# A change to a kernel

A Trainium2 kernel in Tile. Each change is traced through the code before it is run; then its result is given, and at the end why.

## The inputs

From the reference program:

~~~python
D_MODEL = 1024
BATCH = 1
SEQ = 256
DEPTH = 1
DEC_BATCH = 1
DEC_SEQ = 2048
PAST_LEN = 512
GRID_W = 64
EXPAND = 2
D_MIX = EXPAND * D_MODEL
D_SSD = D_MIX // 2
D_CONF = D_MIX - D_SSD
SSD_HEAD_DIM = 64
SSD_HEADS = D_SSD // SSD_HEAD_DIM
SSD_GROUPS = 2
HEADS_PER_GROUP = SSD_HEADS // SSD_GROUPS
D_STATE = 128
SSD_CONV_W = 5
SSD_CONV_CH = D_SSD + 2 * SSD_GROUPS * D_STATE
CHUNK = 128
N_DIR = 2
CONF_CONV_W = 31
EPS = 1e-6
I_Z = D_SSD
I_XBC = I_Z + SSD_CONV_CH
I_DT = I_XBC + N_DIR * SSD_HEADS
I_GA = I_DT + D_CONF
I_GB = I_GA + D_CONF
IN_COLS = I_GB + D_CONF
kernel_name = "hybrid_ssd_conformer_diffusion_step"
_drawn_inputs = setup_inputs
def setup_inputs(seed: int = 0) -> dict:
    key = jax.random.key(seed)
    ks = jax.random.split(key, 24)
    f32 = jnp.float32
    nrm = lambda k, shape, s: jax.random.normal(k, shape, f32) * s
    dt0 = jnp.exp(jax.random.uniform(ks[12], (DEPTH, N_DIR, SSD_HEADS), f32,
                                     np.log(1e-3).astype(np.float32), np.log(1e-1).astype(np.float32)))
    return {
        "x_prompt": nrm(ks[0], (BATCH, SEQ, D_MODEL), 1.0),
        "x_sample": nrm(ks[1], (DEC_BATCH, DEC_SEQ, D_MODEL), 1.0),
        "state_ssd": nrm(ks[2], (DEC_BATCH, DEPTH, N_DIR, SSD_HEADS, SSD_HEAD_DIM, D_STATE), 0.1),
        "c": nrm(ks[3], (DEC_BATCH, D_MODEL), 1.0),
        "c_ctx": nrm(ks[4], (D_MODEL,), 1.0),
        "w_mod": nrm(ks[5], (DEPTH, D_MODEL, 3 * D_MODEL), 0.2 * D_MODEL ** -0.5),
        "b_mod": nrm(ks[6], (DEPTH, 3 * D_MODEL), 0.02),
        "g_pre": 1.0 + nrm(ks[7], (DEPTH, D_MODEL), 0.1),
        "g_post": 1.0 + nrm(ks[8], (DEPTH, D_MODEL), 0.1),
        "w_in": nrm(ks[9], (DEPTH, D_MODEL, IN_COLS), D_MODEL ** -0.5),
        "ssd_conv_w": nrm(ks[10], (DEPTH, SSD_CONV_W, SSD_CONV_CH), SSD_CONV_W ** -0.5),
        "ssd_conv_b": nrm(ks[11], (DEPTH, SSD_CONV_CH), 0.01),
        "ssd_a_log": jnp.log(jax.random.uniform(ks[13], (DEPTH, N_DIR, SSD_HEADS), f32, 1.0, 16.0)),
        "ssd_dt_bias": dt0 + jnp.log(-jnp.expm1(-dt0)),
        "ssd_d": 1.0 + nrm(ks[14], (DEPTH, SSD_HEADS), 0.1),
        "ssd_norm_g": 1.0 + nrm(ks[15], (DEPTH, D_SSD), 0.1),
        "conf_conv_w": nrm(ks[16], (DEPTH, CONF_CONV_W, D_CONF), CONF_CONV_W ** -0.5),
        "conf_conv_b": nrm(ks[17], (DEPTH, D_CONF), 0.01),
        "conf_ln_g": 1.0 + nrm(ks[18], (DEPTH, D_CONF), 0.1),
        "conf_ln_b": nrm(ks[19], (DEPTH, D_CONF), 0.01),
        "w_out": nrm(ks[20], (DEPTH, D_MIX, D_MODEL), D_MIX ** -0.5),
    }
def setup_inputs(seed=0):
    import zlib
    import numpy as np
    out = dict(_drawn_inputs(seed))
    spreads = {}
    factors = {'state_ssd': 8.0,
     'g_post': 5.111,
     'ssd_conv_b': 3.146,
     'ssd_d': 7.882,
     'ssd_norm_g': 5.106,
     'conf_conv_b': 8.0,
     'conf_ln_g': 8.0,
     'conf_ln_b': 64.0}
    for name, (base, spread) in spreads.items():
        noise = np.random.default_rng([zlib.crc32(name.encode()), seed]).standard_normal(out[name].shape)
        drawn = base * np.exp(spread * noise) if base else spread * noise
        out[name] = __import__('jax').numpy.asarray(drawn.astype(out[name].dtype))
    for name, factor in factors.items():
        out[name] = (out[name] * factor).astype(out[name].dtype)
    return out
~~~

## The kernel

This version passes the check below. Parts that the changes do not touch are left out, as marked.

~~~python
from contextlib import ExitStack
import concourse.bass as bass
import concourse.tile as tile
from concourse import mybir
from concourse.masks import make_identity
from concourse._compat import with_exitstack
F32 = mybir.dt.float32
F32R = mybir.dt.float32r
BF16 = mybir.dt.bfloat16
AF = mybir.ActivationFunctionType
ALU = mybir.AluOpType
MUL, ADD, SUB, MAX, MIN = ALU.mult, ALU.add, ALU.subtract, ALU.max, ALU.min
PSUM = bass.MemoryType.PSUM
DRAM = bass.MemoryType.DRAM
P = 128
D = 1024
KT = D // P
NH = 16
HD = 64
NT = 18
NCTX = 2
LAT = 2048
EPS = 1e-6
HTILES = 9
BLK = 3
BN = BLK * P
NK1 = 6
Z0, XBC0, DT0, GA0, GB0, GS0 = 0, 1024, 2560, 2592, 3616, 4640
NCT = 12
# ... lines 30 to 35 left out
NEG = -1.0e30
LN_FLOOR = 2.0611536181902037e-09
def merge(a, na, b, nb):
    steps, x, y = [], 0, 0
    for _ in range(na + nb):
        if y * na >= x * nb and x < na or y >= nb:
            steps.append(a)
            x += 1
        else:
            steps.append(b)
            y += 1
# ... lines 47 to 53 stand in the diff
    nc = tc.nc
    V, S, G, T, DMA = nc.vector, nc.scalar, nc.gpsimd, nc.tensor, nc.sync
    const = ctx.enter_context(tc.tile_pool(name="const", bufs=1))
    psp = ctx.enter_context(tc.tile_pool(name="psum", bufs=1, space=PSUM))
    drp = ctx.enter_context(tc.tile_pool(name="dram", bufs=1, space=DRAM))
    def bank(tag, name):
        return psp.tile([P, 512], F32, tag=tag, name=name, bufs=4)
    def dram(name, shape):
        return drp.tile(shape, F32, tag=name, name=name)
    XB = [dram(f"xb{h}", [NCT * P, n]) for h, n in ((0, N1), (1, N2))]
    HALO = dram("halo", [NCT, P, 130])
    ZS = [dram(f"zs{h}", [D, HTILES * P]) for h in range(2)]
    GL = [dram(f"gl{j}", [P, NT * P]) for j in range(KT)]
    GS = [dram(f"gs{h}", [D, HTILES * P]) for h in range(2)]
    CVC = dram("cvc", [NCTX * P, D])
    CVL = dram("cvl", [LAT, D])
    YP = [dram(f"yp{i}", [P, D]) for i in range(NT)]
    ST = [dram(f"st{i}", [P, D]) for i in range(NT)]
# ... lines 72 to 74 left out
    def xb_slice(i, c0, n):
        h = 0 if i < 8 else 1
        off = i * P if i < 2 else (258 + (i - 2) * P if i < 8 else (i - 8) * P)
# ... lines 78 to 81 left out
    ident = const.tile([P, P], F32, name="ident")
# ... lines 83 to 87 left out
    ones = const.tile([P, P], F32, name="ones")
# ... lines 89 to 91 left out
    SH = const.tile([P, 2, KT], F32, name="SH")
    lnq = const.tile([P, 4, KT], F32, name="lnq")
# ... lines 94 to 97 left out
    b3 = lambda t: t.rearrange("p (h c) -> p h c", c=HD)
    bh = lambda t: t.unsqueeze(2).to_broadcast([P, 8, HD])
    def rstd_of(pool, ms, name):
        r = pool.tile([P, 1], F32, tag="rstd", name=name, bufs=4)
        G.tensor_tensor(r, ms, nhalf, ALU.pow)
        return r
# ... lines 104 to 109 left out
    def state_out(d, Ssrc, pool, tag, bufs):
        for g in range(2):
            ps = bank("ss", f"so{d}{g}")
            for c in range(4):
                T.transpose(ps[:, c * P:(c + 1) * P], Ssrc[g][:, c * P:(c + 1) * P], ident)
            so = pool.tile([P, 512], F32, tag=tag, name=f"son{d}{g}", bufs=bufs)
# ... lines 116 to 123 stand in the diff
            for c in range(4):
                T.transpose(ps[:, c * P:(c + 1) * P], st[:, 4 * g + c, :], ident)
            S.copy(Sdst[g], ps)
    ph_h = ExitStack()
    hp = ph_h.enter_context(tc.tile_pool(name="hp", bufs=1, side="right"))
    wp = ph_h.enter_context(tc.tile_pool(name="wp", bufs=1, side="right"))
    evp = ph_h.enter_context(tc.tile_pool(name="evp", bufs=1, side="right"))
    ph_a = ExitStack()
    pa = ph_a.enter_context(tc.tile_pool(name="pa", bufs=1))
    ph_c = ExitStack()
    cp = ph_c.enter_context(tc.tile_pool(name="cp", bufs=1, side="right"))
    def ev(name):
        return evp.tile([P, BN], F32, tag="ev", name=name, bufs=4)
    def big(name):
        return cp.tile([P, D], F32, tag="x4", name=name, bufs=2)
    def slab(name):
        return cp.tile([P, 1284], F32, tag="c5", name=name, bufs=4)
    rw = pa.tile([P, 64], F32, name="rw")
    DMA.dma_start(rw, rows[0:64].partition_broadcast(P))
    dcol = pa.tile([P, 8], F32, name="dcol")
# ... lines 144 to 146 left out
    nega = pa.tile([P, 32], F32, name="nega")
# ... lines 148 to 151 left out
    G.affine_select(triu, ones, pattern=[[1, P]], compare_op=ALU.is_ge, fill=0.0, base=0, channel_multiplier=-1)
    G.affine_select(tril, ones, pattern=[[-1, P]], compare_op=ALU.is_ge, fill=0.0, base=0, channel_multiplier=1)
# ... lines 154 to 157 left out
    wdt = pa.tile([P, KT, 32], F32, name="wdt")
    DMA.dma_start(wdt, w_in[:, DT0:DT0 + 32].rearrange("(k p) n -> p k n", p=P))
    DT = pa.tile([P, HTILES, 32], F32, name="DT")
    WB = pa.tile([P, NT, 32], F32, name="WB")
    WS = pa.tile([P, NT, 32], F32, name="WS")
    eTf = pa.tile([P, NT, NH], F32, name="eTf")
    Sf = [pa.tile([P, 512], F32, name=f"Sf{g}") for g in range(2)]
    sc = pa.tile([P, 2, 8], F32, name="sc")
    csl = cv[:, C_C:C_C + 16].rearrange("p (a k) -> p a k", k=8)
    S.activation(sc, csl, AF.Tanh, scale=0.5)
    V.tensor_scalar(sc, sc, 0.5, 0.5, MUL, ADD)
    V.tensor_tensor(sc, sc, csl, MUL)
    mps = [bank("mm", f"mps{n}") for n in range(4)]
    for k in range(KT):
        wm = [hp.tile([P, D], F32, tag=f"h{k % 3}{'ab'[n]}", name=f"wm{k}_{n}") for n in range(2)]
        for n in range(2):
            DMA.dma_start(wm[n], w_mod[k * P:(k + 1) * P, n * D:(n + 1) * D])
        for n in range(4):
            T.matmul(mps[n][0:2, :], sc[:, :, k], wm[n // 2][:, (n % 2) * 512:(n % 2 + 1) * 512],
                     start=(k == 0), stop=(k == KT - 1))
    mcol = bank("ss", "mcol")
    for q in range(16):
        m = ev(f"mr{q}")[0:2, :P]
        (V.tensor_copy if q % 2 else S.copy)(m, mps[q // 4][0:2, (q % 4) * P:(q % 4 + 1) * P])
        T.transpose(mcol[:, 2 * q:2 * q + 2], m, ident[0:2, 0:2])
    mc = mcol[:, 0:32].rearrange("p (s k a) -> p s a k", s=2, k=8)
    V.tensor_tensor(SH, mc[:, 0], cv[:, C_BSH:C_BSH + 8].unsqueeze(1).to_broadcast([P, 2, 8]), ADD)
# ... lines 185 to 194 stand in the diff
            DMA.dma_start(xt, xa[i * P:(i + 1) * P, :])
            junk = cp.tile([P, D], BF16, tag="junk", name=f"xj{i}", bufs=1)
# ... lines 197 to 225 stand in the diff
        for u in range(2):
            ks = slice(4 * u, 4 * u + 4)
            wr = wp.tile([P, 4, P], F32, tag="wr", name=f"wr{c0}_{len(wcols)}{u}", bufs=3)
            DMA.dma_start(wr, w_in[u * 512:(u + 1) * 512, c0:c0 + P].rearrange("(k p) n -> p k n", p=P))
            S.copy(wh[:, ks, :], wr)
            G.tensor_tensor(wl[:, ks, :], wr, wh[:, ks, :].bitcast(F32), SUB)
        return wh, wl
    wcols = []
    for half in range(2):
        wcols += [XBC0 + ct * P for ct in range(NCT)]
        for j in range(8):
            wcols += [GB0 + j * P, GA0 + j * P]
        wcols += [Z0 + j * P for j in range(8)] + [GS0 + j * P for j in range(8)]
    wq = []
    def next_w():
        while len(wq) < 3 and wcols:
            wq.append(load_w(wcols.pop(0)))
        return wq.pop(0)
    def mm_cm(ps, w, h):
        wh, wl = w
        hh, hl = h
        for k in range(KT):
# ... lines 248 to 265 stand in the diff
        V.tensor_tensor(s2, s, s, MUL)
        V.tensor_scalar(q, s2, 1.0 / 15.0, None, MUL)
        for m in (13, 11, 9, 7, 5, 3):
            V.scalar_tensor_tensor(q, q, 1.0 / m, s2, ADD, MUL)
        V.scalar_tensor_tensor(q, q, 1.0, s, ADD, MUL)
# ... lines 271 to 277 stand in the diff
        yield
        pc = bank("ss", f"pc{half}")
# ... lines 280 to 296 stand in the diff
            T.transpose(pl[:w, 0:P], lcf[:, a * P:a * P + w], ident)
            lr = ev(f"lr{half}{a}")
            V.tensor_copy(lr[:w, 0:P], pl[:w, 0:P])
            S.activation(lr[:w, P:2 * P], pl[:w, 0:P], AF.Exp)
# ... lines 301 to 307 stand in the diff
            G.memset(raw[:, 0:2], 0.0)
            G.memset(raw[:, 258:260], 0.0)
        else:
            DMA.dma_start(raw[:, 0:130], HALO[ct])
# ... lines 312 to 363 stand in the diff
            wg = big(f"wg{k}")
            DMA.dma_start(wg, w_mod[k * P:(k + 1) * P, 2 * D:3 * D])
            for a in range(2):
                if k == 0:
                    V.tensor_scalar(acc[a][:, :D], wg, sc[:, a, 0:1], None, MUL)
                else:
                    V.scalar_tensor_tensor(acc[a][:, :D], wg, sc[:, a, k:k + 1], acc[a][:, :D], MUL, ADD)
            yield
        br = [slab("bgr0")[0:1, :D], slab("bgr1")[0:1, :D]]
        DMA.dma_start(br[0], bg_row)
        DMA.dma_start(br[1], gp_row)
        for a in range(2):
            for n in range(2):
                ps = bank("ss", f"gp{a}{n}")
                cs = slice(n * 512, (n + 1) * 512)
                T.matmul(ps[0:1, :], ones[:, 0:1], acc[a][:, cs], start=True, stop=True)
                o = big(f"gr{a}{n}")[0:1, :512]
                V.tensor_tensor(o, ps[0:1, :], br[0][:, cs], ADD)
                V.tensor_tensor(o, o, br[1][:, cs], MUL)
                DMA.dma_start(GGD[a:a + 1, cs], o)
        yield
    def ctx_conv(j):
        g = big(f"cg{j}")
        G.memset(g[:, 0:15], 0.0)
        G.memset(g[:, 271:286], 0.0)
        DMA.dma_start(g[:, 15:271], GL[j][:, 0:256])
        yield
        acc = g[:, 512:768]
        w0 = C_CONFW + j * CW
        V.tensor_scalar(acc, g[:, 0:256], cv[:, w0:w0 + 1], cfb2[:, j:j + 1], MUL, ADD)
        for t in range(1, CW):
            V.scalar_tensor_tensor(acc, g[:, t:t + 256], cv[:, w0 + t:w0 + t + 1], acc, MUL, ADD)
            if t % 6 == 0:
                yield
        ps = bank("ss", f"cps{j}")
        for t in range(2):
            T.transpose(ps[:, t * P:(t + 1) * P], acc[:, t * P:(t + 1) * P], ident)
        o = g[:, 768:1024]
        S.mul(o, ps[:, :256], 0.5)
        DMA.dma_start(CVC[:, j * P:(j + 1) * P].rearrange("(t p) c -> p t c", p=P),
                      o.rearrange("p (t c) -> p t c", c=P))
        yield
    def lat_conv(j, lp, kbuf):
# ... lines 407 to 418 left out
        def expand(u):
            kt = kbuf[u % 2]
            for c4 in range(4):
                rs = slice(c4 * 32, (c4 + 1) * 32)
# ... lines 423 to 430 left out
        for u in range(4):
            kt = kbuf[u % 2]
            ps = bank("ss", f"cp{j}_{u}")
            for q in range(4):
                for h in range(2):
                    T.matmul(ps[h * 64:(h + 1) * 64, q * P:(q + 1) * P], x[:, h * 16 + u * 4 + q, :], kt[:, h * 4 + q, :],
# ... lines 437 to 439 left out
            yield
            V.scalar_tensor_tensor(vt[:, ::-1, u * 16:(u + 1) * 16].rearrange("p r c -> p c r"),
                                   ps.rearrange("p (c r) -> p c r", r=32), 0.5,
                                   cbb[:, u * 16:(u + 1) * 16].unsqueeze(2).to_broadcast([P, 16, 32]), MUL, ADD)
# ... lines 444 to 446 left out
        yield
    def pass_a(i):
        half, il = i // HTILES, i % HTILES
        xT = pa.tile([P, 8, P], F32, tag="xT", name=f"xT{i}", bufs=1)
        DMA.dma_start(xT, xb_slice(i, 0, 8))
        bc = pa.tile([P, 4, P], F32, tag="bc", name=f"bc{i}", bufs=2)
        DMA.dma_start(bc, xb_slice(i, 8, 4))
        el = None
        if i != 0:
            el = pa.tile([P, 8, P], F32, tag="el", name=f"el{i}", bufs=1)
            decay_rows(el, i, 0)
# ... lines 458 to 474 stand in the diff
        def mix(g, hq):
# ... lines 476 to 494 stand in the diff
            for t in range(4):
                h = hq * 4 + t
# ... lines 497 to 524 stand in the diff
            G.tensor_tensor(yg[g], xT[:, 4 * g:4 * g + 4, :],
                            dcol[:, 4 * g:4 * g + 4].unsqueeze(2).to_broadcast([P, 4, P]), MUL)
        def close(g):
            y = yg[g]
            V.tensor_tensor(y, y, py[g].rearrange("p (q l) -> p q l", l=P), ADD)
            if i != 0:
                G.tensor_tensor(y, y, po[g], ADD)
            DMA.dma_start(YP[i][:, g * 512:(g + 1) * 512], y.rearrange("p q l -> p (q l)"))
        load_lb(0, 0)
        yield
        pb = bank("ss", f"pb{i}")
        for g in range(2):
# ... lines 537 to 577 stand in the diff
        for a, _ in enumerate(blocks):
            want = min(total, -(-total * (a + 1) // n))
            while done < want:
                next(side[done], None)
                done += 1
        while done < total:
            next(side[done], None)
            done += 1
# ... lines 586 to 632 stand in the diff
    wo1 = ph_1.enter_context(tc.tile_pool(name="wo1", bufs=1))
    p1 = ph_1.enter_context(tc.tile_pool(name="p1", bufs=1))
    WH, WL = {}, {}
    def load_wo(k, pool, stage):
        wl = pool.tile([P, D], F32R, name=f"wol{k}", tag=f"wol{k}")
        wh = pool.tile([P, D], F32R, name=f"woh{k}", tag=f"woh{k}")
        wr = stage(k)
        DMA.dma_start(wr, w_out[k * P:(k + 1) * P, :])
        if k < 8:
            g = cv[:, C_NORMG + k:C_NORMG + k + 1]
            S.activation(wh, wr, AF.Copy, scale=g)
            V.scalar_tensor_tensor(wl, wr, g, wh.bitcast(F32), MUL, SUB)
        else:
            S.copy(wh, wr)
            V.tensor_tensor(wl, wr, wh.bitcast(F32), SUB)
        WH[k], WL[k] = wh, wl
    y8 = lambda t: t.rearrange("p (q l) -> p q l", l=P)
    Sb = [p1.tile([P, 512], F32, name=f"Sb{g}") for g in range(2)]
    def ytile(name):
        return p1.tile([P, 8, P], F32, tag="y", name=name, bufs=2)
    def ssd_pre(i, first):
        ct = p1.tile([P, 2, P], F32, tag="ct", name=f"ct{i}", bufs=1)
        DMA.dma_start(ct, xb_slice(i, 10, 2))
        y = ytile(f"y{i}")
        DMA.dma_start(y.rearrange("p q l -> p (q l)"), YP[i])
        z = p1.tile([P, 8, P], F32, tag="z", name=f"z{i}", bufs=1)
        DMA.dma_start(z, chan_slice(ZS, i))
        if not first:
            el = p1.tile([P, 8, P], F32, tag="el", name=f"elb{i}", bufs=1)
            decay_rows(el, i, 1)
        for g in range(2):
            gs = slice(4 * g, 4 * g + 4)
            st = p1.tile([P, 512], F32, tag="st", name=f"stl{i}{g}", bufs=1)
            DMA.dma_start(st, ST[i][:, g * 512:(g + 1) * 512])
            if not first:
                po = bank("ss", f"qo{i}{g}")
                for q in range(4):
                    T.matmul(po[:, q * P:(q + 1) * P], Sb[g][:, q * P:(q + 1) * P], ct[:, g, :], start=True, stop=True)
                V.tensor_tensor(el[:, gs, :], el[:, gs, :], y8(po), MUL)
                V.tensor_tensor(y[:, gs, :], y[:, gs, :], el[:, gs, :], ADD)
                G.tensor_tensor(b3(Sb[g]), b3(Sb[g]), bh(eTb[:, i, g * 8:(g + 1) * 8]), MUL)
                G.tensor_tensor(Sb[g], Sb[g], st, ADD)
            else:
                V.tensor_copy(Sb[g], st)
        V.tensor_tensor(y, y, z, MUL)
        S.activation(z, y, AF.Square)
        G.tensor_tensor(z[:, 0:4, :], z[:, 0:4, :], z[:, 4:8, :], ADD)
        G.tensor_tensor(z[:, 0:2, :], z[:, 0:2, :], z[:, 2:4, :], ADD)
        G.tensor_tensor(z[:, 0, :], z[:, 0, :], z[:, 1, :], ADD)
        return y, z
    def ssd_norm(i, yz):
        y, z = yz
        pm = bank("ss", f"pm{i}")
        T.matmul(pm[:, 0:1], z[:, 0, :], ones[:, 0:1], start=True, stop=True)
        ms = p1.tile([P, 1], F32, tag="ms", name=f"yms{i}", bufs=2)
        V.tensor_scalar(ms, pm[:, 0:1], 1.0 / D, 4.0 * EPS, MUL, ADD)
        r = rstd_of(p1, ms, f"yr{i}")
        return y, r, pm
    def ssd_scale(i, yrp):
        y, r, pm = yrp
        T.matmul(pm[:, P:2 * P], r.to_broadcast([P, P]), ident, start=True, stop=True)
# ... lines 694 to 711 stand in the diff
    for k in range(NK1, 16):
        load_wo(k, wo2, lambda k: p2.tile([P, D], F32, tag=("o", "xr")[k % 2], name=f"wst{k}", bufs=1))
    gg = {}
    def load_gg(a):
# ... lines 716 to 718 left out
    def conf_pre(i):
        n = p2.tile([P, D], F32, tag="cn", name=f"cn{i}", bufs=1)
        DMA.dma_start(n, CVC[i * P:(i + 1) * P, :] if i < 2 else CVL[(i - 2) * P:(i - 1) * P, :])
        bs = p2.tile([P, 12], F32, tag="bs", name=f"bs{i}", bufs=2)
        for h in range(2):
            V.bn_stats(bs[:, 6 * h:6 * h + 6], n[:, h * 512:(h + 1) * 512])
        mv = p2.tile([P, 2], F32, tag="mv", name=f"mv{i}", bufs=2)
        V.bn_aggr(mv, bs)
        V.tensor_scalar(mv[:, 1:2], mv[:, 1:2], EPS, None, ADD)
        r = rstd_of(p2, mv[:, 1:2], f"cr{i}")
        V.tensor_scalar(n, n, mv[:, 0:1], r, SUB, MUL)
        return n
    def conf_post(i, n):
        gs = p2.tile([P, 8, P], F32, tag="gs", name=f"gsl{i}", bufs=1)
        DMA.dma_start(gs, chan_slice(GS, i))
        ph = p2.tile([P, 8, P], F32R, tag="ph", name=f"ph{i}", bufs=1)
        pl = p2.tile([P, 8, P], F32R, tag="pl", name=f"pl{i}", bufs=1)
        for g in range(2):
            ps = bank("ss", f"ct{i}{g}")
            th = p2.tile([P, 4, P], F32, tag="th", name=f"th{i}{g}", bufs=1)
# ... lines 739 to 753 left out
    def out_part(pso, hl, k0, k1):
        a, b = hl
        for k in range(k0, k1):
            for m, (lhs, w) in enumerate(((a, WH[k]), (a, WL[k]), (b, WH[k]))):
                for n in range(2):
                    T.matmul(pso[n], lhs[:, k % 8, :], w[:, n * 512:(n + 1) * 512],
                             start=(k == 0 and m == 0), stop=(k == 15 and m == 2))
    def finish(i, pso):
        x = p2.tile([P, D], F32, tag="xr", name=f"xr{i}", bufs=1)
        DMA.dma_start(x, xa[i * P:(i + 1) * P, :])
        o = p2.tile([P, D], F32, tag="o", name=f"o{i}", bufs=1)
        ms = p2.tile([P, 2], F32, tag="ms2", name=f"oms{i}", bufs=2)
        for n in range(2):
            S.activation(o[:, n * 512:(n + 1) * 512], pso[n], AF.Square, accum_out=ms[:, n:n + 1])
        V.tensor_tensor(ms[:, 0:1], ms[:, 0:1], ms[:, 1:2], ADD)
        V.tensor_scalar(ms[:, 0:1], ms[:, 0:1], 1.0 / D, EPS, MUL, ADD)
        r = rstd_of(p2, ms[:, 0:1], f"or{i}")
        g = gg[1 if i < NCTX else 0]
        for n in range(2):
            cs = slice(n * 512, (n + 1) * 512)
            V.scalar_tensor_tensor(o[:, cs], pso[n], r, g[:, cs], MUL, MUL)
        V.tensor_tensor(o, o, x, ADD)
        dst = y_ctx[i * P:(i + 1) * P, :] if i < NCTX else y_lat[(i - NCTX) * P:(i - NCTX + 1) * P, :]
        DMA.dma_start(dst, o)
    load_gg(0)
    n = conf_pre(order[0])
    yh = {order[0]: yt}
    pso = {}
    def banks(i):
        pso[i] = [bank("mm", f"op{i}_{q}") for q in range(2)]
    i, j = order[0], order[1]
    banks(i)
    yz = ssd_pre(j, False)
    out_part(pso[i], yh[i], 0, 4)
    yr = ssd_norm(j, yz)
    out_part(pso[i], yh[i], 4, 8)
    yh[j] = ssd_scale(j, yr)
# ... lines 791 to 814 stand in the diff
        finish(i, pso[i])
    state_out(1, Sb, p1, "st", 1)
    ph_1.close()
_SHAPES = [((NCTX * P, D), "float32"), ((LAT, D), "float32"), ((2, NH, HD, P), "float32")]
def kernel(**inputs):
    import numpy as np
    import concourse.bacc as _bacc
    from concourse.bass_utils import run_bass_kernel_spmd as _run
    a = {k: np.asarray(v) for k, v in inputs.items()}
    chan = lambda v, n: v.reshape(n, P).T
    cols = np.concatenate(
        [
            a["ssd_conv_w"][0].T.reshape(NCT, P, 5).transpose(1, 0, 2).reshape(P, NCT * 5),
            chan(a["ssd_conv_b"][0], NCT),
# ... lines 829 to 832 left out
            a["conf_conv_w"][0].T.reshape(8, P, CW).transpose(1, 0, 2).reshape(P, 8 * CW),
# ... lines 834 to 861 left out
    args = [nc.dram_tensor(k, v.shape, mybir.dt.from_np(v.dtype), kind="ExternalInput").ap() for k, v in arrays.items()]
    for i, (shape, dtype) in enumerate(_SHAPES):
        args.append(nc.dram_tensor(f"out_{i}", shape, mybir.dt.from_np(np.dtype(dtype)), kind="ExternalOutput").ap())
# ... lines 865 to 869 left out
~~~

## The check

Each version is built for the chip and then run in the instruction-level simulator with its race detector on. The run must end, and the outputs must be finite and agree with the reference within bounds. A version can fail by a data race, a semaphore race, a deadlock, NaN or inf, wrong values, a read of memory that it has not written, or a refusal by the build. The simulator fills memory that was never written with NaN and refuses most reads of bytes that still belong to an earlier tile. Tile gives a tile its slot at its first write; tiles of one tag take their slots in the order in which the code first writes them, while other ready work may be reordered; a deadlock over slots is found when the kernel is built.

## Change 1, to the kernel above

~~~diff
--- before.py
+++ after.py
@@ -47,7 +47,7 @@
     return steps
 def take(gen, n):
     for _ in range(n):
-        yield next(gen)
+        yield next(gen, None)
 @with_exitstack
 def backbone_kernel(ctx, tc, xa, xt_in, cols, rows, wconv, conf_b, gp_row, bg_row, state0, w_mod, w_in, w_out,
                     y_ctx, y_lat, new_state):
@@ -116,8 +116,7 @@
             S.copy(so, ps)
             DMA.dma_start(new_state[d, g * 8:(g + 1) * 8].rearrange("(c h) p n -> (h p) c n", h=2),
                           so.rearrange("p (c n) -> p c n", n=P))
-    def state_in(d, Sdst, pool, tag, bufs):
-        st = pool.tile([P, 8, P], F32, tag=tag, name=f"sti{d}", bufs=bufs)
+    def state_in(d, Sdst, st):
         DMA.dma_start(st, state0[d].rearrange("(c h) p n -> (h p) c n", h=2))
         for g in range(2):
             ps = bank("ss", f"si{d}{g}")
@@ -185,10 +184,11 @@
     V.tensor_tensor(S1, mc[:, 1], cv[:, C_BSC:C_BSC + 8].unsqueeze(1).to_broadcast([P, 2, 8]), ADD)
     V.tensor_scalar(S1, S1, 1.0, None, ADD)
     V.tensor_tensor(S1, S1, cv[:, C_GPRE:C_GPRE + 8].unsqueeze(1).to_broadcast([P, 2, 8]), MUL)
-    def hprep(b):
+    def hprep(b, out):
         hh = hp.tile([P, KT, BN], F32R, tag=f"h{b % 3}a", name=f"hh{b}")
         hl = hp.tile([P, KT, BN], F32R, tag=f"h{b % 3}b", name=f"hl{b}")
-        pr = bank("ss", f"pr{b}")
+        out.append((hh, hl))
+        rs = []
         for t in range(BLK):
             i = b * BLK + t
             xt = big(f"xin{i}")
@@ -197,29 +197,42 @@
             ms = evp.tile([P, 1], F32, tag="ms", name=f"ms{i}", bufs=3)
             S.activation(junk, xt, AF.Square, accum_out=ms)
             V.tensor_scalar(ms, ms, 1.0 / D, EPS, MUL, ADD)
-            r = rstd_of(evp, ms, f"xr{i}")
-            T.matmul(pr[:, t * P:(t + 1) * P], r.to_broadcast([P, P]), ident, start=True, stop=True)
+            rs.append(rstd_of(evp, ms, f"xr{i}"))
+        yield
+        pr = bank("ss", f"pr{b}")
+        for t in range(BLK):
+            T.matmul(pr[:, t * P:(t + 1) * P], rs[t].to_broadcast([P, P]), ident, start=True, stop=True)
         pd = bank("ss", f"pd{b}")
+        ts = {}
+        def split(k):
+            t = ts.pop(k)
+            q = k % 4
+            T.matmul(pd[q * 32:(q + 1) * 32, :BN], wdt[:, k, :], t, start=(k < 4), stop=(k >= 4))
+            V.tensor_copy(hh[:, k, :], t)
+            (V if k % 4 == 3 else G).tensor_tensor(hl[:, k, :], t, hh[:, k, :].bitcast(F32), SUB)
         for k in range(KT):
-            t = ev(f"ht{b}_{k}")
+            t = ts[k] = ev(f"ht{b}_{k}")
             DMA.dma_start(t, xt_in[k * P:(k + 1) * P, b * BN:(b + 1) * BN])
             V.tensor_tensor(t, t, pr[:, :BN], MUL)
             parts = ((0, 256, 1), (256, BN, 0)) if b == 0 else ((0, BN, 0),)
             for c0, c1, a in parts:
                 S.activation(t[:, c0:c1], t[:, c0:c1], AF.Identity, bias=SH[:, a, k:k + 1], scale=S1[:, a, k:k + 1])
-            q = k % 4
-            T.matmul(pd[q * 32:(q + 1) * 32, :BN], wdt[:, k, :], t, start=(k < 4), stop=(k >= 4))
-            V.tensor_copy(hh[:, k, :], t)
-            (V if k % 2 else G).tensor_tensor(hl[:, k, :], t, hh[:, k, :].bitcast(F32), SUB)
+            if k > 0:
+                split(k - 1)
+            yield
+        split(KT - 1)
+        yield
         d4 = ev(f"d4_{b}")
         S.copy(d4, pd[:, :BN])
+        yield
         pt = bank("ss", f"pdt{b}")
         for t in range(BLK):
             T.transpose(pt[:, t * P:(t + 1) * P], d4[:, t * P:(t + 1) * P], ident)
+        yield
         t0 = (b % BLK) * BLK
         V.tensor_reduce(DT[:, t0:t0 + BLK, :], pt[:, :BN].rearrange("p (t q h) -> p t h q", t=BLK, q=4),
                         mybir.AxisListType.X, ADD)
-        return hh, hl
+        yield
     def load_w(c0):
         wl = wp.tile([P, KT, P], F32R, tag="wl", name=f"wl{c0}_{len(wcols)}", bufs=3)
         wh = wp.tile([P, KT, P], F32R, tag="wh", name=f"wh{c0}_{len(wcols)}", bufs=3)
@@ -248,18 +261,20 @@
             T.matmul(ps[:, :BN], wh[:, k, :], hh[:, k, :], start=(k == 0), stop=False)
             T.matmul(ps[:, :BN], wh[:, k, :], hl[:, k, :], start=False, stop=False)
             T.matmul(ps[:, :BN], wl[:, k, :], hh[:, k, :], start=False, stop=(k == KT - 1))
+            yield
     def dt_post(half):
         n = HTILES
         sl = slice(half * n, half * n + n)
-        ta, tb, tcx = slab(f"dta{half}"), slab(f"dtb{half}"), slab(f"dtc{half}")
+        tb = slab(f"dtb{half}")
         v = DT
         f3 = lambda t, o: t[:, o:o + n * 32].rearrange("p (i h) -> p i h", h=32)
-        e, s, q, dt = f3(ta, 0), f3(ta, 288), f3(ta, 576), f3(ta, 864)
-        s2, la, lc, tot = f3(tb, 0), f3(tb, 288), f3(tb, 576), f3(tb, 864)
-        ld = f3(tcx, 0)
+        e, ld = WS[:, sl, :], WB[:, sl, :]
+        s, q, s2, dt = f3(tb, 0), f3(tb, 288), f3(tb, 576), f3(tb, 864)
+        lc, tot, la = s, q, s2
         V.tensor_tensor(v, v, rw[:, 0:32].unsqueeze(1).to_broadcast([P, n, 32]), ADD)
         V.scalar_tensor_tensor(e, v, -1.0, v, MUL, MAX)
         S.activation(e, e, AF.Exp, scale=-1.0)
+        yield
         V.tensor_scalar(s, e, 2.0, None, ADD)
         V.reciprocal(s, s)
         V.tensor_tensor(s, s, e, MUL)
@@ -271,7 +286,9 @@
         V.tensor_scalar(dt, v, 0.0, None, MAX)
         V.scalar_tensor_tensor(dt, q, 2.0, dt, MUL, ADD)
         V.tensor_scalar(ld, dt, LN_FLOOR, None, MAX)
+        yield
         S.activation(ld, ld, AF.Ln)
+        yield
         V.tensor_scalar(e, v, 20.0, 0.0, ADD, MIN)
         V.tensor_tensor(ld, ld, e, ADD)
         V.tensor_tensor(la, dt, nega.unsqueeze(1).to_broadcast([P, n, 32]), MUL)
@@ -280,17 +297,19 @@
         pt = bank("ss", f"pt{half}")
         for d, mat in ((0, triu), (1, tril)):
             T.matmul(pc[:, d * n * NH:(d + 1) * n * NH], mat, la[:, :, d * NH:(d + 1) * NH], start=True, stop=True)
+        T.matmul(pt[:, 0:n * 32], ones, la, start=True, stop=True)
+        yield
+        for d in range(2):
             V.tensor_copy(lc[:, :, d * NH:(d + 1) * NH],
                           pc[:, d * n * NH:(d + 1) * n * NH].rearrange("p (i h) -> p i h", h=NH))
-        T.matmul(pt[:, 0:n * 32], ones, la, start=True, stop=True)
         V.tensor_copy(tot, pt[:, 0:n * 32].rearrange("p (i h) -> p i h", h=32))
-        V.tensor_tensor(WB[:, sl, :], ld, lc, SUB)
-        V.tensor_tensor(e, WB[:, sl, :], tot, ADD)
-        S.activation(WS[:, sl, :], e, AF.Exp)
+        V.tensor_tensor(ld, ld, lc, SUB)
+        V.tensor_tensor(e, ld, tot, ADD)
+        S.activation(e, e, AF.Exp)
         S.activation(eTf[:, sl, :], tot[:, :, 0:NH], AF.Exp)
         S.activation(eTb[:, sl, :], tot[:, :, NH:32], AF.Exp)
         yield
-        lcf = tb[:, 576:864]
+        lcf = tb[:, 0:288]
         for a in range(3):
             w = min(4, n - 4 * a) * 32
             pl = bank("ss", f"pl{half}{a}")
@@ -301,7 +320,7 @@
             DMA.dma_start(LT[half][a * P:a * P + w, :], lr[:w, 0:P])
             DMA.dma_start(EL[half][a * P:a * P + w, :], lr[:w, P:2 * P])
         yield
-    def xbc_unit(half, ct, hb):
+    def xbc_unit(half, ct, hb, tails):
         w = next_w()
         raw = slab(f"raw{half}_{ct}")
         if half == 0:
@@ -312,52 +331,80 @@
             G.memset(raw[:, 1282:1284], 0.0)
         for b in range(BLK):
             ps = bank("mm", f"xp{half}_{ct}_{b}")
-            mm_cm(ps, w, hb[b])
+            yield from mm_cm(ps, w, hb[b])
             if half == 0 and b == 0:
                 S.copy(raw[:, 2:258], ps[:, 0:256])
                 S.copy(raw[:, 260:388], ps[:, 256:384])
             else:
                 o = (4 if half == 0 else 130) + b * BN
                 S.copy(raw[:, o:o + BN], ps[:, 0:BN])
-            yield
+        tails.append(conv5(half, ct, raw))
+    def conv5(half, ct, raw):
         n = N1 if half == 0 else N2
         a = slab(f"cva{half}_{ct}")
-        th = slab(f"cvt{half}_{ct}")
         S.activation(a[:, :n], raw[:, 0:n], AF.Identity, bias=cwh[:, C_CONVB + ct:C_CONVB + ct + 1],
                      scale=cwh[:, ct * 5:ct * 5 + 1])
+        if half == 0:
+            DMA.dma_start(HALO[ct], raw[:, 1026:1156])
+        yield
         for t in range(1, 5):
             V.scalar_tensor_tensor(a[:, :n], raw[:, t:t + n], cwh[:, ct * 5 + t:ct * 5 + t + 1], a[:, :n], MUL, ADD)
-        S.activation(th[:, :n], a[:, :n], AF.Tanh)
-        V.scalar_tensor_tensor(a[:, :n], th[:, :n], 1.0, a[:, :n], ADD, MUL)
+        yield
+        S.activation(raw[:, :n], a[:, :n], AF.Tanh)
+        yield
+        V.scalar_tensor_tensor(a[:, :n], raw[:, :n], 1.0, a[:, :n], ADD, MUL)
         DMA.dma_start(XB[half][ct * P:(ct + 1) * P, :], a[:, :n])
-        if half == 0:
-            DMA.dma_start(HALO[ct], raw[:, 1026:1156])
-        yield
+        yield
+    def xbc_phase(half, hb, prep, dtp):
+        tails = []
+        def tail_step():
+            if tails and next(tails[0], 0) == 0:
+                tails.pop(0)
+                if tails:
+                    next(tails[0], 0)
+        first = [xbc_unit(half, ct, hb, tails) for ct in range(2)]
+        for b in range(BLK):
+            for u in first:
+                for _ in range(8):
+                    next(u)
+                    if b < BLK - 1:
+                        next(prep, None)
+        for u in first:
+            next(u, None)
+        m = 0
+        for _ in chain(xbc_unit(half, ct, hb, tails) for ct in range(2, NCT)):
+            m += 1
+            if m % 5 == 0:
+                tail_step()
+            if m % 14 == 7:
+                next(dtp, None)
+        while tails:
+            tail_step()
+            next(dtp, None)
+        for _ in dtp:
+            pass
     def gab_unit(half, j, hb):
         wb = next_w()
         wa = next_w()
         for b in range(BLK):
             pg = bank("mm", f"gb{half}_{j}_{b}")
-            mm_cm(pg, wb, hb[b])
+            yield from mm_cm(pg, wb, hb[b])
             th = ev(f"gth{half}_{j}_{b}")
             S.activation(th, pg[:, :BN], AF.Tanh, scale=0.5)
-            yield
             pa_ = bank("mm", f"ga{half}_{j}_{b}")
-            mm_cm(pa_, wa, hb[b])
+            yield from mm_cm(pa_, wa, hb[b])
             V.scalar_tensor_tensor(th, th, 1.0, pa_[:, :BN], ADD, MUL)
             o = (half * BLK + b) * BN
             DMA.dma_start(GL[j][:, o:o + BN], th)
-            yield
     def silu_unit(half, c0, dst, j, hb):
         w = next_w()
         for b in range(BLK):
             ps = bank("mm", f"sp{half}_{c0}_{j}_{b}")
-            mm_cm(ps, w, hb[b])
+            yield from mm_cm(ps, w, hb[b])
             th = ev(f"sth{half}_{c0}_{j}_{b}")
             S.activation(th, ps[:, :BN], AF.Tanh, scale=0.5)
             V.scalar_tensor_tensor(th, th, 1.0, ps[:, :BN], ADD, MUL)
             DMA.dma_start(dst[half][j * P:(j + 1) * P, b * BN:(b + 1) * BN], th)
-            yield
     def gate_rows():
         acc = [slab(f"gacc{a}") for a in range(2)]
         for k in range(KT):
@@ -458,17 +505,19 @@
         E = {}
         def load_lb(g, hq):
             for d in range(2):
-                lb = pa.tile([P, 4, P], F32, tag=f"lb{d}", name=f"lb{i}{g}{hq}{d}", bufs=3 - d)
+                lb = pa.tile([P, 4, P], F32, tag=f"lb{d}", name=f"lb{i}{g}{hq}{d}", bufs=4)
                 r0 = il * 32 + d * NH + g * 8 + hq * 4
                 DMA.dma_start(lb.rearrange("p h l -> p (h l)"),
                               LT[half][r0:r0 + 4, :].rearrange("h l -> (h l)").partition_broadcast(P))
                 E[g, hq, d] = lb
+        def mask(g, hq):
+            for d in range(2):
+                sg = 1 - 2 * d
+                G.affine_select(E[g, hq, d], E[g, hq, d], pattern=[[0, 4], [sg, P]], compare_op=ALU.is_ge, fill=NEG,
+                                base=0, channel_multiplier=-sg)
         def decay(g, hq):
             for d in range(2):
                 lb = E[g, hq, d]
-                sg = 1 - 2 * d
-                G.affine_select(lb, lb, pattern=[[0, 4], [sg, P]], compare_op=ALU.is_ge, fill=NEG, base=0,
-                                channel_multiplier=-sg)
                 c = d * NH + g * 8 + hq * 4
                 for h in range(4):
                     S.activation(lb[:, h, :], lb[:, h, :], AF.Exp, bias=WB[:, i, c + h:c + h + 1])
@@ -476,19 +525,20 @@
             a = E[g, hq, 0]
             V.tensor_tensor(a, a, E[g, hq, 1], ADD)
             V.tensor_tensor(a, a, cb[:, g, :].unsqueeze(1).to_broadcast([P, 4, P]), MUL)
-        xt, py, pst, po = {}, {}, {}, {}
+        xt, px, py, pst, po = {}, {}, {}, {}, {}
         def x_in(g):
-            px = bank("ss", f"px{i}{g}")
+            px[g] = bank("ss", f"px{i}{g}")
             for c in range(4):
-                T.transpose(px[:, c * P:(c + 1) * P], xT[:, 4 * g + c, :], ident)
+                T.transpose(px[g][:, c * P:(c + 1) * P], xT[:, 4 * g + c, :], ident)
+        def x_out(g):
             xt[g] = pa.tile([P, 512], F32, tag="xt", name=f"xt{i}{g}", bufs=2)
-            S.copy(xt[g], px)
+            S.copy(xt[g], px[g])
         xw = {}
         def weigh(g):
             for d in range(2):
                 xw[g, d] = pa.tile([P, 512], F32, tag="xw", name=f"xw{i}{g}{d}", bufs=2)
                 c = d * NH + g * 8
-                G.tensor_tensor(b3(xw[g, d]), b3(xt[g]), bh(WS[:, i, c:c + 8]), MUL)
+                V.tensor_tensor(b3(xw[g, d]), b3(xt[g]), bh(WS[:, i, c:c + 8]), MUL)
         def diag(g, hq):
             if hq == 0:
                 py[g] = bank("ss", f"py{i}{g}")
@@ -497,28 +547,28 @@
                 j, q = h % 2, h // 2
                 T.matmul(py[g][j * HD:(j + 1) * HD, q * P:(q + 1) * P], xt[g][:, h * HD:(h + 1) * HD],
                          E[g, hq, 0][:, t, :], start=True, stop=True)
-        def states(g):
+        def off(g):
             if i != 0:
                 po[g] = bank("ss", f"po{i}{g}")
                 for q in range(4):
                     T.matmul(po[g][:, q * P:(q + 1) * P], Sf[g][:, q * P:(q + 1) * P], bc[:, 2 + g, :],
                              start=True, stop=True)
-            for d in range(2):
-                p = bank("ss", f"pst{i}{g}{d}")
-                T.matmul(p, bt[:, g, :], xw[g, d], start=True, stop=True)
-                if d == 1:
-                    sb = pa.tile([P, 512], F32, tag="sb", name=f"sb{i}{g}", bufs=1)
-                    S.copy(sb, p)
-                    DMA.dma_start(ST[i][:, g * 512:(g + 1) * 512], sb)
-                elif i != 0:
-                    G.tensor_tensor(b3(Sf[g]), b3(Sf[g]), bh(eTf[:, i, g * 8:(g + 1) * 8]), MUL)
-                    V.tensor_tensor(Sf[g], Sf[g], p, ADD)
-                else:
-                    V.tensor_copy(Sf[g], p)
+        def state(g, d):
+            pst[g, d] = bank("ss", f"pst{i}{g}{d}")
+            T.matmul(pst[g, d], bt[:, g, :], xw[g, d], start=True, stop=True)
+        def carry(g):
             if i != 0:
+                G.tensor_tensor(b3(Sf[g]), b3(Sf[g]), bh(eTf[:, i, g * 8:(g + 1) * 8]), MUL)
                 w = pa.tile([P, 4, P], F32, tag="yo", name=f"yo{i}{g}", bufs=1)
                 V.tensor_tensor(w, po[g].rearrange("p (q l) -> p q l", l=P), el[:, 4 * g:4 * g + 4, :], MUL)
                 po[g] = w
+                V.tensor_tensor(Sf[g], Sf[g], pst[g, 0], ADD)
+            else:
+                V.tensor_copy(Sf[g], pst[g, 0])
+        def keep(g):
+            sb = pa.tile([P, 512], F32, tag="sb", name=f"sb{i}{g}", bufs=1)
+            S.copy(sb, pst[g, 1])
+            DMA.dma_start(ST[i][:, g * 512:(g + 1) * 512], sb)
         yg = {}
         def skip(g):
             yg[g] = pa.tile([P, 4, P], F32, tag="yg", name=f"yg{i}{g}", bufs=2)
@@ -537,41 +587,72 @@
             T.transpose(pb[:, g * P:(g + 1) * P], bc[:, g, :], ident)
         for g in range(2):
             T.matmul(pb[:, (2 + g) * P:(3 + g) * P], bc[:, g, :], bc[:, 2 + g, :], start=True, stop=True)
+        x_in(0)
+        mask(0, 0)
+        load_lb(0, 1)
+        yield
         bt = pa.tile([P, 2, P], F32, tag="bt", name=f"bt{i}", bufs=1)
         cb = pa.tile([P, 2, P], F32, tag="cb", name=f"cb{i}", bufs=1)
         S.copy(bt, pb[:, 0:256])
         S.copy(cb, pb[:, 256:512])
-        x_in(0)
+        x_out(0)
         decay(0, 0)
-        load_lb(0, 1)
+        x_in(1)
+        mask(0, 1)
+        load_lb(1, 0)
         yield
         weigh(0)
         mix(0, 0)
+        x_out(1)
         decay(0, 1)
-        x_in(1)
-        load_lb(1, 0)
+        mask(1, 0)
+        skip(0)
+        load_lb(1, 1)
         yield
         diag(0, 0)
-        states(0)
+        off(0)
+        state(0, 0)
         mix(0, 1)
         decay(1, 0)
-        skip(0)
-        load_lb(1, 1)
+        mask(1, 1)
+        skip(1)
         yield
         diag(0, 1)
+        state(0, 1)
+        carry(0)
         weigh(1)
         mix(1, 0)
         decay(1, 1)
+        yield
+        diag(1, 0)
+        off(1)
+        state(1, 0)
+        keep(0)
         close(0)
-        yield
-        diag(1, 0)
-        states(1)
         mix(1, 1)
-        skip(1)
         yield
         diag(1, 1)
+        state(1, 1)
+        carry(1)
+        yield
+        keep(1)
         close(1)
         yield
+        if i == NCTX - 1:
+            state_out(0, Sf, pa, "yo", 1)
+            state_in(0, Sf, big("sti0").rearrange("p (q n) -> p q n", n=P))
+            yield
+    def scan(tiles):
+        gens = [pass_a(i) for i in tiles]
+        live, t = [], 0
+        while gens or live:
+            if gens and t % 6 == 0:
+                live.append(gens.pop(0))
+            for g in list(live):
+                if next(g, 0) == 0:
+                    live.remove(g)
+            t += 1
+            yield
     def interleave(blocks, side, n):
         done = 0
         total = len(side)
@@ -586,47 +667,44 @@
     def chain(gens):
         for g in gens:
             yield from g
-    def state_swap():
-        state_out(0, Sf, pa, "yo", 1)
-        state_in(0, Sf, pa, "xT", 1)
-        yield
+    def run(gen):
+        for _ in gen:
+            pass
+    def post(half):
+        return chain([gab_unit(half, j, hb) for j in range(8)] + [silu_unit(half, Z0, ZS, j, hb) for j in range(8)]
+                     + [silu_unit(half, GS0, GS, j, hb) for j in range(6)])
     hb = []
-    first = [xbc_unit(0, ct, hb) for ct in range(3)]
+    run(hprep(0, hb))
+    xbc_phase(0, hb, chain([hprep(1, hb), hprep(2, hb)]), dt_post(0))
+    extra = chain([gate_rows()] + [ctx_conv(j) for j in range(8)])
+    interleave(post(0), merge(scan(range(8)), 51, extra, 9 + 8 * 7), 90 * 8)
+    hb2 = []
+    last = [silu_unit(0, GS0, GS, 6, hb), silu_unit(0, GS0, GS, 7, hb)]
+    prep = hprep(3, hb2)
     for b in range(BLK):
-        hb.append(hprep(b))
-        for u in first:
-            next(u)
-    for u in first:
-        next(u, None)
-    interleave(chain(xbc_unit(0, ct, hb) for ct in range(3, NCT)), [dt_post(0)] * 3, 9)
-    blocks = chain([gab_unit(0, j, hb) for j in range(8)] + [silu_unit(0, Z0, ZS, j, hb) for j in range(8)]
-                   + [silu_unit(0, GS0, GS, j, hb) for j in range(8)])
-    scan = chain([pass_a(0), pass_a(1), state_swap()] + [pass_a(i) for i in range(2, 8)])
-    extra = chain([gate_rows()] + [ctx_conv(j) for j in range(8)])
-    interleave(blocks, merge(scan, 57, extra, 9 + 8 * 7), 96)
-    hb = []
-    first = [xbc_unit(1, ct, hb) for ct in range(3)]
-    for b in range(BLK):
-        hb.append(hprep(b + BLK))
-        for u in first:
-            next(u)
-    for u in first:
-        next(u, None)
-    interleave(chain(xbc_unit(1, ct, hb) for ct in range(3, NCT)), [dt_post(1)] * 3, 9)
+        for u in last:
+            for _ in range(8):
+                next(u)
+                if b > 0:
+                    next(prep, None)
+    for u in last:
+        run(u)
+    run(prep)
+    hb = hb2
+    xbc_phase(1, hb, chain([hprep(4, hb), hprep(5, hb)]), dt_post(1))
     ph_c.close()
     ph_l = ExitStack()
     lp = ph_l.enter_context(tc.tile_pool(name="lp", bufs=1, side="right"))
     kbuf = [lp.tile([P, 8, P], F32, name=f"kbuf{u}") for u in range(2)]
     for u in range(2):
         G.memset(kbuf[u], 0.0)
-    blocks = chain([gab_unit(1, j, hb) for j in range(8)] + [silu_unit(1, Z0, ZS, j, hb) for j in range(8)]
-                   + [silu_unit(1, GS0, GS, j, hb) for j in range(8)])
-    scan = chain([pass_a(i) for i in range(8, NT)])
+    blocks = chain([post(1), silu_unit(1, GS0, GS, 6, hb), silu_unit(1, GS0, GS, 7, hb)])
     extra = chain([lat_conv(j, lp, kbuf) for j in range(8)])
-    for a in range(8):
-        next(blocks)
-    last = []
-    interleave(take(blocks, 76), merge(scan, 70, extra, 8 * 7), 76)
+    sc_ = scan(range(8, NT))
+    interleave(take(blocks, 64), [sc_] * 8, 64)
+    interleave(take(blocks, 74 * 8), merge(sc_, 55, extra, 8 * 6), 74 * 8)
+    run(sc_)
+    run(extra)
     ph_l.close()
     ph_a.close()
     ph_1 = ExitStack()
@@ -694,18 +772,23 @@
         V.tensor_tensor(y, y, pm[:, P:2 * P].unsqueeze(1).to_broadcast([P, 8, P]), MUL)
         return ssd_hl(i, y)
     def ssd_hl(i, y):
-        yh = p1.tile([P, 8, P], F32R, tag="yh", name=f"yh{i}", bufs=1)
-        yl = p1.tile([P, 8, P], F32R, tag="yl", name=f"yl{i}", bufs=1)
+        yh = p1.tile([P, 8, P], F32R, tag="yh", name=f"yh{i}", bufs=2)
+        yl = p1.tile([P, 8, P], F32R, tag="yl", name=f"yl{i}", bufs=2)
         S.copy(yh, y)
         V.tensor_tensor(yl, y, yh.bitcast(F32), SUB)
         return yh, yl
     for k in range(NK1):
         load_wo(k, wo1, lambda k: ytile(f"wst{k}").rearrange("p q l -> p (q l)"))
-    state_in(1, Sb, p1, "z", 1)
+    state_in(1, Sb, p1.tile([P, 8, P], F32, tag="z", name="sti1", bufs=1))
     order = list(range(NT - 1, NCTX - 1, -1)) + [1, 0]
-    for _ in blocks:
-        pass
-    yt = ssd_scale(order[0], ssd_norm(order[0], ssd_pre(order[0], False)))
+    i = order[0]
+    run(take(blocks, 32))
+    yz = ssd_pre(i, False)
+    run(take(blocks, 24))
+    yr = ssd_norm(i, yz)
+    run(take(blocks, 16))
+    yt = ssd_scale(i, yr)
+    run(blocks)
     ph_h.close()
     p2 = ph_1.enter_context(tc.tile_pool(name="p2", bufs=1))
     wo2 = ph_1.enter_context(tc.tile_pool(name="wo2", bufs=1, side="right"))
@@ -791,24 +874,24 @@
     for a, i in enumerate(order):
         pt = conf_post(i, n)
         nxt = order[a + 1] if a + 1 < NT else None
-        if a < 2 and nxt is not None:
-            if a == 0:
-                banks(nxt)
-                out_part(pso[nxt], yh[nxt], 0, 8)
-        if a > 1:
+        if a == 0:
+            banks(nxt)
+            out_part(pso[nxt], yh[nxt], 0, 8)
+        elif a > 1:
             banks(i)
-            out_part(pso[i], yh[i], 0, 4)
+            out_part(pso[i], yh[i], 0, 3)
         if a > 0 and nxt is not None:
             yz = ssd_pre(nxt, nxt == NCTX - 1)
+        if nxt is not None:
+            n = conf_pre(nxt)
         if a > 1:
-            out_part(pso[i], yh[i], 4, 8)
+            out_part(pso[i], yh[i], 3, 8)
+        out_part(pso[i], pt, 8, 10)
         if a > 0 and nxt is not None:
             yr = ssd_norm(nxt, yz)
-        out_part(pso[i], pt, 8, 12)
+        out_part(pso[i], pt, 10, 12)
         if a > 0 and nxt is not None:
             yh[nxt] = ssd_scale(nxt, yr)
-        if nxt is not None:
-            n = conf_pre(nxt)
         out_part(pso[i], pt, 12, 16)
         if i == 1:
             load_gg(1)
~~~

### Trace

1. Hunks in the diff's order.
 - `take` gets a default.
 - `state_in` receives its staging tile.
 - `hprep` becomes a generator with 13 yields and a delayed `split`, touching tags `ev`, `rstd`, `ss` and `h*`.
 - `mm_cm` yields once per k.
 - `dt_post` uses one slab plus `WS`/`WB` slices as scratch.
 - `xbc_unit` hands its tail to `conv5`; `xbc_phase` drives both.
 - `gab_unit` and `silu_unit` delegate their yields.
 - `pass_a` gets `lb` bufs=4, `mask`, `x_out`, `off`, `state`, `carry`, `keep`; `scan` overlaps tiles.
 - The driver sections get new counts.
 - `yh`/`yl` get bufs=2, and the final loop is reordered.

2. `hprep` order. Yields: 1 after `rs`, 8 in the k loop, 1 after `split(KT - 1)`, then d4, transpose and reduce: 13. `split(k - 1)` runs after t of k-1 was activated, so hh, hl and pd read finished data. At most two `ht` tiles are live of four. `start=(k < 4)` still starts each of four quadrants once; the Trainium skill's PSUM page has `first_mm` clear per bank and quadrant, so the four groups in `pd` do not disturb each other. Three `rs` tiles fit bufs=4.

3. Is `hb[1]` complete when used? In `xbc_phase`, b=0 gives 16 calls of prep: 13 finish hprep(1), 3 enter hprep(2). Unit 0's ninth `next` reads `hb[1]` after that. b=1 gives 16 more; hprep(2) needs 10 of them, so `hb[2]` and `DT` are complete before b=2. Each unit gets 24 nexts, then `next(u, None)` appends the tail. The index holds for half 1 as well, since `hb = hb2` already contains hprep(3)'s pair.

4. hprep(3) reuses `h0a`/`h0b`. It is advanced only for b > 0, when both `last` units have issued all b=0 matmuls. 32 calls exceed 13, and `run(prep)` follows. `DT` of half 0 was consumed because `xbc_phase` drains `dtp`.

5. `dt_post` aliases. s feeds s2 and q, q feeds dt, dt feeds ld. Then `la` overwrites s2, which is dead after the q loop. `lc` overwrites s after `q = (q+1)*s`, and `tot` overwrites q after dt. `e` is reused for min(v+20, 0) after its exp was consumed. `ld` minus `lc` leaves WB, and exp(ld+tot) leaves WS, as before. `lcf = tb[:, 0:288]` is s, holding lc. The two matmuls into disjoint columns of `pc` are read after both. Values hold.

6. Slab slots, tag `c5`, four slots. First writes: raw0, raw1, raw2 (m=1), a0 (m=5), dtb (second step, m=21, since the first step writes only DT and WS), raw3 (m=25), a1 (m=25). a0's final product is at m=20, so raw0 and a0 free two slots for dtb and raw3. Then a1 finds raw1, raw2, raw3 and dtb held. Can this close a cycle? raw1 to raw3 need a1 and later tiles, so only dtb can release. The rest of `dt_post` (m=35 to 91) uses `ss` banks, `ev` tiles, WS and WB. Nothing else in this phase holds `ss` or `ev` behind a slab, and no input of it comes from a1. As ready work it proceeds past the blocked a1, its last transpose releases tb, and a1 gets the slot. Later, m=45 has raw2, raw3, a2; m=73 has raw3, raw4, raw5, a3. No cycle, only a stall.

7. `conv5`: HALO is copied at its first step from `raw[:, 1026:1156]`; Tanh overwrites raw two steps later, after every tap. The Tanh writes only `raw[:, :n]`, n = 1026 there, which ends before the columns the DMA reads, so the halo is not overwritten. The last tail is appended at exhaustion and drained by `while tails`.

8. Weights. `first` calls `next_w` in ct order. Load 3 waits for w0's slot, but unit 0 and unit 1 need only w0 and w1. The `last` units pop GS 6 then 7, matching `wcols`, whose next entries are half 1's XBC.

9. `pass_a`, nine yields per tile, tiles started every six ticks. Masks: (0,0) step 2, decay step 3; (0,1) 3/4; (1,0) 4/5; (1,1) 5/6; mixes at 4, 5, 6, 7; diags at 5, 6, 7, 8. Each lb is loaded a step before its mask. xt0 is written at step 3, xt1 at 4. xw: two slots; weigh(1) at step 6 follows state(0,0) and state(0,1). yg, bt, cb, xt of tile i+1 first appear after tile i's last reads (offsets 9, 8, 8, 8).

10. `el` has bufs=1: tile i+1 writes it at tick 6 while carry(1) of tile i reads the old one at tick 7. Does that lock? The new DMA waits for that read. carry(1) needs po1, pst10 and the `yo` slot freed by close(0), all earlier in code and none behind the new el. It stalls only.

11. `ss` banks, four slots. Step 5: py0, po0, pst00. Step 6 adds pst01; carry(0) frees po0 and pst00. Step 7: py1, po1, with py0 and pst01 held; pst10 waits for keep(0) or close(0), neither of which reads pst10. Step 8: pst11; then the next tile's pb and px0 take carry(1)'s two slots. An extra `cp` bank has a reader that needs no later bank. No cycle.

12. State. off(g) of tile i+1 runs at tick 10 or later, after carry(1) at tick 7. In `carry` the scaling of Sf follows off's reads. Tile 1's tenth step is tick 15 and precedes tile 2's off at tick 16. `so` uses `yo` before tile 2's. `sti0` is an x4 tile of [P,1024] viewed as [P,8,128], with `cp` still open.

13. Counts. Half 0: last start 42, nine steps, ticks 0 to 50 = 51. Extra 9+56. post(0): 384+192+144 = 720 = 90*8. Half 1: 54+9 = 63 = 8+55; `run(sc_)` and `run(extra)` cover leftovers. Blocks: 768-64-592 = 112 = 32+24+16+40. At 656 all of ZS (576) is issued, so `ssd_pre(17)` finds z written. GS is completed by `run(blocks)` before `conf_post`.

14. Final loop. a=0 takes banks for nxt (4 mm in all); a>1 takes banks(i) after two finishes. Each accumulation covers k 0 to 16 (for a > 1 as 0-3-8-10-12-16), start once, stop once. conf_pre(nxt) writes `cn` after conf_post(i) read it. yh with two slots holds i and nxt.

15. Operands. V's `weigh`, G's masks and Sf scaling are all in SBUF; PSUM is read by V and S only. V instructions take one PSUM tensor.

16. Space. lb grows by 6 KiB. With cp open, right: 73728+30720+6144+30784 = 141376 bytes plus small ones; pa about 60640; together about 202 KB plus a few KB of const against about 212,800. Const, lp and parts of p2 are in left-out lines, so those totals cannot be formed; yh/yl add 8 KiB in p1.

17. Weighing: no data or order fault was found. The riskiest access is a1's slot against dtb, closed by `lcf` being the last use of tb with no slab behind it; el with one slot is next, closed by carry(1) needing only earlier tiles. Residual risk is space in unseen pools, or a slot lock. The forecast is a pass.

Verdict before the run: it passes the check (chance of passing: 80 in 100).

### Result

The version passed the check.

## Why change 1 passed

A near version deadlocked:

~~~text
DeadlockException: Deadlock detected!
Tile wg2_2040 (needed by I-2041, InstDMACopy from kernel.py::412) is waiting for a slot of tag 'x4' of pool 'cp' (bufs=2); all of that tag's slots are held by wg0_1949, wg1_1974.
Tile dtc0_838 (needed by I-910, InstTensorScalarPtr from kernel.py::288) is waiting for a slot of tag 'c5' of pool 'cp' (bufs=4); all of that tag's slots are held by dta0_836, dtb0_837, raw0_1_551, raw0_2_808.
Tile wh1920_80_1142 (needed by I-1145, InstTensorCopy from kernel.py::243) is waiting for a slot of tag 'wh' of pool 'wp' (bufs=3); all of that tag's slots are held by wh1536_83_799, wh1664_82_922, wh1792_81_1028.
[cut]
~~~

From that version to this one:

~~~diff
--- before.py
+++ after.py
@@ -266,10 +266,10 @@
         n = HTILES
         sl = slice(half * n, half * n + n)
-        ta, tb, tcx = slab(f"dta{half}"), slab(f"dtb{half}"), slab(f"dtc{half}")
+        tb = slab(f"dtb{half}")
         v = DT
         f3 = lambda t, o: t[:, o:o + n * 32].rearrange("p (i h) -> p i h", h=32)
-        e, s, q, dt = f3(ta, 0), f3(ta, 288), f3(ta, 576), f3(ta, 864)
-        s2, la, lc, tot = f3(tb, 0), f3(tb, 288), f3(tb, 576), f3(tb, 864)
-        ld = f3(tcx, 0)
+        e, ld = WS[:, sl, :], WB[:, sl, :]
+        s, q, s2, dt = f3(tb, 0), f3(tb, 288), f3(tb, 576), f3(tb, 864)
+        lc, tot, la = s, q, s2
         V.tensor_tensor(v, v, rw[:, 0:32].unsqueeze(1).to_broadcast([P, n, 32]), ADD)
         V.scalar_tensor_tensor(e, v, -1.0, v, MUL, MAX)
@@ -304,11 +304,11 @@
                           pc[:, d * n * NH:(d + 1) * n * NH].rearrange("p (i h) -> p i h", h=NH))
         V.tensor_copy(tot, pt[:, 0:n * 32].rearrange("p (i h) -> p i h", h=32))
-        V.tensor_tensor(WB[:, sl, :], ld, lc, SUB)
-        V.tensor_tensor(e, WB[:, sl, :], tot, ADD)
-        S.activation(WS[:, sl, :], e, AF.Exp)
+        V.tensor_tensor(ld, ld, lc, SUB)
+        V.tensor_tensor(e, ld, tot, ADD)
+        S.activation(e, e, AF.Exp)
         S.activation(eTf[:, sl, :], tot[:, :, 0:NH], AF.Exp)
         S.activation(eTb[:, sl, :], tot[:, :, NH:32], AF.Exp)
         yield
-        lcf = tb[:, 576:864]
+        lcf = tb[:, 0:288]
         for a in range(3):
             w = min(4, n - 4 * a) * 32
~~~

The weakest place is tag `c5`, with four slots. In the near version `dt_post` took three of them: `ta, tb, tcx = slab(...), slab(...), slab(...)`. By first write the order is raw0, raw1, raw2, a0, dta (m=7), dtb and dtc (m=21), then raw3 and a1 (m=25). Raw0 and a0 leave, and dta and dtb take their slots. Dtc then finds `dta0_836, dtb0_837, raw0_1_551, raw0_2_808`, as the message prints. Dta and dtb need `ld`, which lives in dtc. Raw1 and raw2 need a1 and a2, which come after dtc in the tag's order. The lines on `x4` and `wh` are likely knock-on waits.

The line that prevents this is `tb = slab(f"dtb{half}")`, with `e, ld = WS[:, sl, :], WB[:, sl, :]` and `lc, tot, la = s, q, s2`. Now a1 still meets raw1, raw2, raw3 and dtb, but dtb needs no further slab, so the rest of `dt_post` runs ahead and frees it. The aliases hold because `s`, `q` and `s2` are dead when they are rewritten.

The deciding rule is the check's: tiles of one tag get slots in the code's order of first writes, while other ready work may move.

On a chip. No chip run of this version is shown, and a pass in the simulator leaves that open.

The trace in hindsight. The forecast was right. Step 6 decided it: it found a1 stalled on dtb and showed that "only dtb can release". The near version's message supports the same slot order. One detail is loosely put. The "offsets 9, 8, 8, 8" of step 9 for yg, bt, cb, xt fit the next tile's first writes, in ticks counted from zero as in step 10; tile i's last reads fall at ticks 8, 7, 6 and 7. Read instead as last reads in steps counted from one, the row would be 9, 8, 7, 8, since cb is last read by `mix(1, 1)` in step 7. The conclusion stands either way. The pass settles the doubts about space and about slot locks on `el`, `ss` and `c5`, as far as the build and the simulator see. Step 14's claim on `cn` rested on left-out lines of `conf_post`, and step 16's totals for unseen pools could not be formed.

To carry over. When a generator that holds several tiles of one tag is interleaved with others using that tag, list the first writes in code order and check at each full point that some holder can finish without a later tile of the tag.
